# A change to a kernel

A Trainium2 kernel in raw Bass. Each change is traced through the code before it is run; then its result is given, and at the end why.

## The inputs

From the reference program:

~~~python
D_MODEL = 1024
BATCH = 1
SEQ = 1024
DEPTH = 2
DEC_BATCH = 8
DEC_SEQ = 4
PAST_LEN = 2048
PAGE_SIZE = 128
N_A_LAYERS = DEPTH // 2
N_B_LAYERS = DEPTH - N_A_LAYERS
GLA_HEADS = 4
GLA_DK = D_MODEL // (2 * GLA_HEADS)
GLA_DV = D_MODEL // GLA_HEADS
GLA_QK = GLA_HEADS * GLA_DK
GLA_VD = GLA_HEADS * GLA_DV
GLA_GATE_RANK = 16
GLA_GATE_TAU = 16.0
GLA_CHUNK = 64
GLA_SPLITS = (GLA_QK, 2 * GLA_QK, 2 * GLA_QK + GLA_VD, 2 * GLA_QK + 2 * GLA_VD)
GLA_IN = 2 * GLA_QK + 2 * GLA_VD + GLA_GATE_RANK
ATT_HEAD_DIM = 64
ATT_HEADS = D_MODEL // ATT_HEAD_DIM
ATT_KV_HEADS = max(1, ATT_HEADS // 8)
ATT_GROUP = ATT_HEADS // ATT_KV_HEADS
D_ATT = ATT_HEADS * ATT_HEAD_DIM
KV_W = ATT_KV_HEADS * ATT_HEAD_DIM
WINDOW = 128
WIN_BUF = min(WINDOW, PAST_LEN)
N_BUCKETS = 32
MAX_DISTANCE = 128
D_FF = 2816
CONV_W = 3
EPS = 1e-6
kernel_name = 'yoco_gla_swa_sink_convffn_step'
_drawn_inputs = setup_inputs
def setup_inputs(seed: int = 0) -> dict:
    key = jax.random.key(seed)
    keys = list(jax.random.split(key, 32))
    def nrm(shape, scale):
        return scale * jax.random.normal(keys.pop(), shape, jnp.float32)
    def gain(shape):
        return 1.0 + 0.05 * jax.random.normal(keys.pop(), shape, jnp.float32)
    out = {}
    out['x_prompt'] = nrm((BATCH, SEQ, D_MODEL), 1.0)
    out['x_sample'] = nrm((DEC_BATCH, DEC_SEQ, D_MODEL), 1.0)
    out['state_gla'] = nrm((N_A_LAYERS, DEC_BATCH, GLA_HEADS, GLA_DK, GLA_DV), 0.5)
    out['cache_conv'] = nrm((DEPTH, DEC_BATCH, CONV_W - 1, D_FF), 1.0)
    out['cache_k_win'] = nrm((DEC_BATCH, WIN_BUF, ATT_KV_HEADS, ATT_HEAD_DIM), 1.0)
    out['cache_v_win'] = nrm((DEC_BATCH, WIN_BUF, ATT_KV_HEADS, ATT_HEAD_DIM), 1.0)
    out['g_mix_pre'] = gain((DEPTH, D_MODEL))
    out['g_mix_post'] = gain((DEPTH, D_MODEL))
    out['g_ffn_pre'] = gain((DEPTH, D_MODEL))
    out['g_ffn_post'] = gain((DEPTH, D_MODEL))
    out['w_in_a'] = nrm((N_A_LAYERS, D_MODEL, GLA_IN), D_MODEL ** -0.5)
    out['w_gate_up'] = nrm((N_A_LAYERS, GLA_GATE_RANK, GLA_QK), GLA_GATE_RANK ** -0.5)
    out['b_gate'] = nrm((N_A_LAYERS, GLA_QK), 0.1)
    out['g_gla_out'] = gain((N_A_LAYERS, GLA_DV))
    out['w_out_a'] = nrm((N_A_LAYERS, GLA_VD, D_MODEL), GLA_VD ** -0.5)
    out['g_kv'] = gain((D_MODEL,))
    out['w_kv'] = nrm((D_MODEL, 2 * KV_W), D_MODEL ** -0.5)
    out['rel_bias'] = nrm((N_BUCKETS, ATT_HEADS), 0.5)
    out['w_q_b'] = nrm((N_B_LAYERS, D_MODEL, D_ATT), D_MODEL ** -0.5)
    out['sinks'] = nrm((N_B_LAYERS, ATT_HEADS), 0.5)
    out['w_o_b'] = nrm((N_B_LAYERS, D_ATT, D_MODEL), D_ATT ** -0.5)
    out['w_up'] = nrm((DEPTH, D_MODEL, 2 * D_FF), D_MODEL ** -0.5)
    out['conv_w'] = nrm((DEPTH, CONV_W, D_FF), CONV_W ** -0.5)
    out['conv_b'] = nrm((DEPTH, D_FF), 0.02)
    out['w_down'] = nrm((DEPTH, D_FF, D_MODEL), D_FF ** -0.5)
    return out
def setup_inputs(seed=0):
    import zlib
    import numpy as np
    out = dict(_drawn_inputs(seed))
    spreads = {}
    factors = {'sinks': 8.0, 'conv_b': 3.24}
    for name, (base, spread) in spreads.items():
        noise = np.random.default_rng([zlib.crc32(name.encode()), seed]).standard_normal(out[name].shape)
        drawn = base * np.exp(spread * noise) if base else spread * noise
        out[name] = __import__('jax').numpy.asarray(drawn.astype(out[name].dtype))
    for name, factor in factors.items():
        out[name] = (out[name] * factor).astype(out[name].dtype)
    return out
~~~

## The kernel

This version passes the check below. Parts that the changes do not touch are left out, as marked.

~~~python
import math
from contextlib import ExitStack
import numpy as np
import concourse.bass as bass
from concourse import mybir
fp32 = mybir.dt.float32
fp32r = mybir.dt.float32r
bf16 = mybir.dt.bfloat16
ALU = mybir.AluOpType
ACT = mybir.ActivationFunctionType
AX = mybir.AxisListType
P = 128
# ... lines 13 to 52 left out
HB = HP // WIN
# ... lines 54 to 58 left out
def weight_order():
# ... lines 60 to 106 left out
    def att():
        def query(q):
            X, p = divmod(q, 8)
            put(("aq", X, p), W_M1 + HW * (p // 4) + p % 4)
        def downs(k):
            X, d = divmod(k, 4)
# ... lines 113 to 134 left out
def build(nc, wall, xT, gains, ffnpar, wgate, state, kcT, vc, ck, cv, onehot, masks, smask, bmask,
# ... lines 136 to 143 left out
    with ctx:
# ... lines 145 to 158 left out
        AH = [place(f"act_hi{X}", [P, KT, WX[X]], fp32r) for X in range(2)]
# ... lines 160 to 203 left out
        S = place("gstate", [P, H, DV])
# ... lines 205 to 253 left out
        PS = ctx.enter_context(nc.psum_tensor("banks", [P, 8, 512], fp32))
# ... lines 255 to 307 left out
        ACTS = tally([(i, kind, X) for i, kinds in enumerate((("pre",), ("pre",), ("kv", "mix"), ("pre",)))
# ... lines 309 to 311 left out
        PRE_G = {(0, "pre"): G_MIX_PRE, (1, "pre"): G_FFN_PRE, (2, "kv"): G_KV, (2, "mix"): G_MIX_PRE + 8,
# ... lines 313 to 351 left out
        def project(pe, X, b, c, bank, full, ks=range(KT)):
# ... lines 353 to 387 left out
        def act_square(act, i, kind, X, m):
# ... lines 389 to 391 left out
            elif kind == "post":
                act.wait_ge(dn_add, dn_end(LAST[i, X]))
                before = (1, "pre", 0) if (i, X) == (1, 1) else None
                prior = {(1, 0): (0, "pre", 1), (1, 1): (1, "pre", 0), (2, 0): (1, "pre", 1), (2, 1): (2, "mix", 0),
                         (3, 0): (2, "mix", 1), (3, 1): (3, "pre", 0), (4, 0): (3, "pre", 1), (4, 1): None}[i, X]
# ... lines 397 to 400 left out
            elif i:
# ... lines 402 to 461 left out
        def dve_norm(dve, i, kind, X, m):
            a = ACTS[i, kind, X]
            dve.wait_ge(rs_done, NORMS[i, "kv" if kind == "mix" else kind, X])
            if m:
                dve.wait_ge(al_done, 2 * a - 1)
            elif kind == "mix":
                dve.wait_ge(al_done, 2 * a - 2)
            for n in range(KH):
                last = nc.vector.scalar_tensor_tensor(NM[X][:, n], ACC[X][:, m * KH + n], col(PRE_G[i, kind] + m * KH + n),
                                                      RS[X][:], ALU.mult, ALU.mult)
            last.then_inc(nm_done, 1)
        def act_hi(act, i, kind, X, m):
            a = ACTS[i, kind, X]
            if kind == "mix":
                act.wait_ge(kv_full, KVF[X, 1, len(CHUNKS[X]) - 1])
            act.wait_ge(nm_done, 2 * a - 1 + m)
            nc.scalar.activation(AH[X][:, part(m)], NM[X][:], ACT.Copy).then_inc(ah_done, 1)
# ... lines 479 to 486 left out
        def act_step(act, i, X, step, bank):
            if step in (0, 1):
                act_square(act, i, "post", X, step)
            elif step == 2:
                act_rstd(act, i, "post", X, bank)
                act_h_load(act, i, X, 0)
            elif step == 3:
# ... lines 494 to 499 left out
            elif step == 6:
                act_rstd(act, i, kind, X, bank)
            elif step in (7, 8):
                act_hi(act, i, kind, X, step - 7)
        def dve_step(dve, i, X, step, pairs=(0, 1)):
# ... lines 505 to 507 left out
            elif step in (2, 3):
                dve_post(dve, i, X, step - 2, pairs)
            elif step in (4, 5):
                dve_fold(dve, i, kind, X, step - 4)
            elif step in (6, 7):
                dve_norm(dve, i, kind, X, step - 6)
        def pe_step(pe, i, X, step, bank):
            if step == 2:
                pe_sum(pe, i, "post", X, bank)
            elif step == 6:
# ... lines 518 to 531 left out
        def gla_step(table, u, place_):
            X, h = divmod(u, H)
# ... lines 534 to 538 left out
        def pe_gla(pe):
# ... lines 540 to 573 left out
            def turn(u):
                X, h = divmod(u, H)
# ... lines 576 to 582 left out
                def level(s):
# ... lines 584 to 586 left out
                    elif u:
# ... lines 588 to 596 left out
                def by_token():
                    pe.wait_ge(v_ev_, VR[u, 1, len(CHUNKS[X]) - 1])
                    if u in SUMS_AT:
                        pe.wait_ge(ms_done, NORMS[SUMS_AT[u]])
                    for i in range(HB + X):
                        n = CH if i < HB else SAMP
                        for d in range(2):
                            last = nc.tensor.transpose(PS[0:n, i // 2, (i % 2) * DV + d * P:(i % 2) * DV + (d + 1) * P],
                                                       O[:, d, i * CH:i * CH + n], ident[:])
                    last.then_inc(vt_full, 1)
# ... lines 607 to 666 left out
                by_token()
# ... lines 668 to 732 left out
        def dve_gla(dve):
# ... lines 734 to 821 left out
            def turn(u):
                X, h = divmod(u, H)
# ... lines 824 to 930 left out
        def act_gla(act):
# ... lines 932 to 993 left out
            def turn(u):
                X, h = divmod(u, H)
# ... lines 996 to 1073 left out
                elif u == 0:
# ... lines 1075 to 1152 left out
        def dve_ffn(dve, f):
            l, X = divmod(f, 2)
# ... lines 1155 to 1212 left out
            for t in range(FT):
# ... lines 1214 to 1216 left out
                if f == 1 and t in (11, 13):
                    dve_norm(dve, 2, "mix", 0, (t - 11) // 2)
# ... lines 1219 to 1225 left out
                if t % 2 == 0 and t:
                    adds(t // 2 - 1)
                lo(t)
            adds(FG - 1)
        def act_ffn(act, f):
            l, X = divmod(f, 2)
            n = len(CHUNKS[X])
            W, cv = WX[X], (HP, HUW - 2)[X]
            if X == 0:
                act.wait_ge(dn_full, DN[f, 0])
                act.wait_ge(fp_in, 16 * l + 16)
                act.wait_ge(u0_set, l + 1)
            def bias(t):
                T_, U, C = FT * f + t, UB[:, t % 2], CB[:, t % 2]
                for c, (o, w_) in enumerate(CHUNKS[X]):
                    act.wait_ge(u_full, TILE[f, t, c])
                    if c == 0 and T_ >= 2:
                        act.wait_ge(cn, T_ - 1)
                    bank = t % 2 if n == 1 else c
                    end = min(o + w_, HP)
                    last = nc.scalar.activation(U[:, 2 + o:2 + end], PS[:, bank, 0:end - o], ACT.Copy)
                    if o + w_ > HP:
                        last = nc.scalar.activation(U[:, HUP:HUW].rearrange("p (b s) -> p b s", s=2 + LS)[:, :, 2:2 + LS],
                                                    PS[:, bank, end - o:w_].rearrange("p (b s) -> p b s", s=LS), ACT.Copy)
                    last.then_inc(u_ev, 1)
                round_after(act, ("u", f, t))
                act.wait_ge(u_ev, TILE[f, t, n - 1])
                if X:
                    act.wait_ge(pre, FT * l + t + 1)
                if t >= 2:
                    act.wait_ge(h_made, TILE[f, t - 2, n - 1])
                elif X:
                    act.wait_ge(h_made, TILE[f - 1, FT - 2 + t, 0])
                nc.scalar.activation(C[:, 0:cv], U[:, 2:2 + cv], ACT.Identity, bias=PAR[:, t, 19:20],
                                     scale=PAR[:, t, 18:19]).then_inc(cb, 1)
            def gelu(t):
                C = CB[:, t % 2]
                act.wait_ge(cv2, FT * f + t + 1)
                nc.scalar.activation(C[:, 0:cv], C[:, 0:cv], ACT.Gelu_apprx_tanh).then_inc(gl, 1)
            def hi(t):
                act.wait_ge(h_made, TILE[f, t, n - 1])
                nc.scalar.activation(HH[:, t % 2, 0:W], HF[:, t % 2, 0:W], ACT.Copy).then_inc(hh, 1)
            def downs_done(g):
                act.wait_ge(dn_full, dn_end((f, g)))
                for t in range(2):
                    round_after(act, ("d", f, g, t))
            for t in range(FT):
                bias(t)
                if f == 1 and t == 11:
                    for x, dst in ((0, KTT), (1, VTT)):
                        act.wait_ge(kv_full, KVF[0, x, 0])
                        nc.scalar.activation(dst[:, 0:HP], PS[:, 6 + x, 0:HP], ACT.Copy).then_inc(kv_ev, 1)
                        round_after(act, ("kv", 0, x))
                act.wait_ge(val_full, TILE[f, t, n - 1])
                round_after(act, ("val", f, t))
                if f == 1 and t == 13:
                    act.wait_ge(kt_full, 1)
                    nc.scalar.activation(VTOK[:, 0:HB].rearrange("p a n -> p (a n)"), PS[:, 6], ACT.Copy).then_inc(kt_ev, 1)
                gelu(t)
                if t % 2 == 0 and t:
                    downs_done(t // 2 - 1)
                hi(t)
                step = ACT_STEPS.get(t)
                if step is not None and (step < 4 or f < 3):
                    act_step(act, *FFN_PASS[f], step, 6)
                if f == 1 and t in (11, 13):
                    act_hi(act, 2, "mix", 0, (t - 11) // 2)
                if f == 3 and t == 5:
                    act_y_store(act, 0)
            downs_done(FG - 1)
        def act_y_store(act, X):
            for m in range(2):
                act.wait_ge(ha_done, 2 * POSTS[4, X] - 1 + m)
                for c, a, b, o in SEGS[X]:
                    act.dma_start(yT[c, :, part(m), a:b], ACC[X][:, part(m), o:o + b - a]).then_inc(y_out, 16)
        NIT, PAIRS, WINDOWS = 16 * HB, 16, 8
        def it_of(g):
            q, i = divmod(g, HB)
            X = q // 8
            return X, q, i, HB * X + i, (WIN if g % (8 * HB) % HB == 0 and X == 0 else 0)
# ... lines 1306 to 1316 stand in the diff
            def query(q, ks):
                X, p = divmod(q, 8)
                pe.wait_ge(w_lo, BLK["aq", X, p] + 1)
                for c in range(len(CHUNKS[X])):
                    if ks is not SECOND and q:
                        k = (q - 1) // 2
                        if c == 0 or q != 8:
                            pe.wait_ge(q_ev, AQ[0, 7, 0] if q == 8 else AQ[X, p, c] - len(CHUNKS[X]))
                        if q == 7:
                            pe.wait_ge(kt_ev, 3)
                        if q == 8 and c:
                            pe.wait_ge(dn_add, dn_end(group(1)))
                        if q >= 9 and q % 2 and c:
                            pe.wait_ge(dn_add, dn_end(group(k - 2)))
                        if q >= 11 and q % 2 and c == 0:
                            pe.wait_ge(xsa, 3 * (k - 5) + 3)
                            if q >= 13:
                                pe.wait_ge(ms_done, NORMS[3, "post" if q == 13 else "pre", 0])
                    project(pe, X, BLK["aq", X, p], c, 5 + c, q_full, ks)
            def scores(g):
                X, q, i, blk, x0 = it_of(g)
                if i == 0:
                    pe.wait_ge(q_ev, AQ[X, q % 8, len(CHUNKS[X]) - 1])
                    if g in (0, NIT // 2):
                        pe.wait_ge(kg_in[X], 16 * 2 * NKV)
                if g:
                    pe.wait_ge(sa, g)
                for e in range(2):
                    x = slice(64 * e, 64 * e + 64)
                    last = nc.tensor.matmul(PS[:, e, x0:2 * WIN], Q1[x, q % 2, i * WIN:(i + 1) * WIN],
                                            KG[x, q % 8 // 4, (blk - 1) * WIN + x0:(blk + 1) * WIN], start=True, stop=True)
                last.then_inc(sf, 1)
            def transposed(g):
                X, q, i, blk, x0 = it_of(g)
                pe.wait_ge(sc, g + 1)
                if g >= 2:
                    pe.wait_ge(te, g - 1)
                for e in range(2):
                    for k in range(x0 // WIN, 2):
                        m = 2 * e + k
                        last = nc.tensor.transpose(PS[:, 2 + g % 2, m * P:(m + 1) * P], EX[:, g % 2, e, k * WIN:(k + 1) * WIN],
                                                   ident[:])
                last.then_inc(tf, 1)
            def values(g):
                X, q, i, blk, x0 = it_of(g)
                pe.wait_ge(te, g + 1)
                if g >= 2 and g % 2 == 0:
                    pe.wait_ge(xl, g // 2)
                    if X and g % 8 == 2:
                        pe.wait_ge(xsa, 3 * (g // 8 - 4) + 1)
                o, n = WIN * (g % 2), HD * (q % 8 // 4)
                for e in range(2):
                    for k in range(x0 // WIN, 2):
                        last = nc.tensor.matmul(PS[64 * e:64 * e + 64, 4, o:o + WIN], VTOK[:, blk - 1 + k, n:n + HD],
                                                PT[:, g % 2, 2 * e + k], start=(k == x0 // WIN), stop=(k == 1))
                last.then_inc(of, 1)
            def downs(k, units):
                _, X, d = group(k)
                for t in range(2):
                    pe.wait_ge(w_lo, BLK["ao", X, d, t] + 1)
                if units[0] == 0:
                    pe.wait_ge(xl, 4 * k + 4)
                    if X:
                        pe.wait_ge(xol, d + 1)
                    if k == 0:
                        pe.wait_ge(ms_done, NORMS[2, "kv", 1])
                    elif k == 1:
                        pe.wait_ge(kv_ev, KVF[1, 1, 1])
                    else:
                        pe.wait_ge(q_ev, AQ[1, min(2 * k - 4, 7), 1])
                for m in units:
                    down_unit(pe, X, group(k), m, [BLK["ao", X, d, t] for t in range(2)],
                              [OH1[:, (2 * k + t) % 3] for t in range(2)], [OL1[:, (2 * k + t) % 3] for t in range(2)],
                              6 + m % 2, 2)
            def keys_values(x, m):
                pe.wait_ge(al_done, 2 * ACTS[2, "kv", 1] - 1 + m)
                pe.wait_ge(w_lo, BLK["kv", 1, x] + 1)
                pe.wait_ge(dn_add, dn_end(group(0)))
                for c in range(2):
                    if x:
                        pe.wait_ge(kv_ev, KVF[1, 0, c])
                    project(pe, 1, BLK["kv", 1, x], c, 6 + c, kv_full, (FIRST, SECOND)[m])
            def by_token(r):
                pe.wait_ge(kv_ev, KVF[1, 1, 1])
                pe.wait_ge(q_ev, AQ[0, 6, 0])
                pe.wait_ge(kt_ev, 1 + r)
                tiles = [(VTT, i) for i in range(HB)] if r == 0 else [(VTT, HB), (KTT, HB - 1), (KTT, HB)]
                for x, (src, i) in enumerate(tiles):
                    n = P if i < HB else SAMP
                    last = nc.tensor.transpose(PS[0:n, 5, x * P:(x + 1) * P], src[:, i * P:i * P + n], ident[:])
                last.then_inc(kt_full, 1)
            def s_query(d, e):
                return QS[64 * e:64 * e + 64, 2 * d % 4:2 * d % 4 + 2].rearrange("p t m -> p (t m)")
            def s_scores(d, half):
                if half:
                    pe.wait_ge(xsa, 3 * d + 2)
                else:
                    pe.wait_ge(kc_in, 32 * (d // 2) + 32)
                    pe.wait_ge(q_ev, AQ[1, min(2 * d + 2, 7), 1])
                for e in range(2):
                    x = slice(64 * e, 64 * e + 64)
                    last = nc.tensor.matmul(PS[x, 5, :], s_query(d, e),
                                            KCG[x, 4 * half:4 * half + 4].rearrange("p b k -> p (b k)"), start=True, stop=True)
                last.then_inc(xsf, 1)
            def s_new(d):
                pe.wait_ge(qs_ev, 2 * d + 2)
                for e in range(2):
                    x = slice(64 * e, 64 * e + 64)
                    last = nc.tensor.matmul(PS[x, 4, 2 * WIN:2 * WIN + SAMP], s_query(d, e), KG[x, d // 2, SEQ:T],
                                            start=True, stop=True)
                last.then_inc(xsn, 1)
            def s_transposed(d, r):
                pe.wait_ge(xsc, d + 1)
                if r:
                    pe.wait_ge(xte, 3 * d + r)
                elif d:
                    pe.wait_ge(dn_add, dn_end(group(d + 3)))
                else:
                    pe.wait_ge(dn_add, dn_end(group(3)))
                for b in range(4 * r, 4 * r + 4) if r < 2 else ():
                    last = nc.tensor.transpose(PS[:, 7, b % 4 * P:(b % 4 + 1) * P], SX[:, b * WIN:(b + 1) * WIN], ident[:])
                if r == 2:
                    last = nc.tensor.transpose(PS[0:SAMP, 7, 0:P], SX[:, SEQ:T], ident[:])
                last.then_inc(xtf, 1)
            def s_values(d):
                pe.wait_ge(xte, 3 * d + 3)
                pe.wait_ge(vc_in, 16 * (d // 2) + 16)
                for e in range(2):
                    y = slice(64 * e, 64 * e + 64)
                    for b in range(NB):
                        nc.tensor.matmul(PS[y, 7, 0:2 * SAMP], VCG[:, b], PX[:, b, y], start=(b == 0), stop=False)
                    last = nc.tensor.matmul(PS[y, 7, 0:2 * SAMP], VTOK[0:SAMP, 8, HD * (d // 2):HD * (d // 2) + HD], PXN[:, y],
                                            start=False, stop=True)
                last.then_inc(xof, 1)
            pe.wait_ge(al_done, 2 * ACTS[2, "mix", 0])
# ... lines 1452 to 1459 stand in the diff
                if w < 2 and k < 8:
                    query(2 * k + 1, (FIRST, SECOND)[w])
                elif w < 4 and k < 7:
                    if k == 3 and w == 2:
                        pe.wait_ge(al_done, 2 * ACTS[2, "mix", 1])
                    query(2 * k + 2, (FIRST, SECOND)[w - 2])
                if k == 2 and w < 4:
                    keys_values(w // 2, w % 2)
                if 2 <= s < NIT + 2:
                    transposed(s - 2)
# ... lines 1470 to 1481 stand in the diff
                    if w < 3 and d:
                        s_transposed(d - 1, w)
# ... lines 1484 to 1490 stand in the diff
        def dve_att(dve):
            rest_after(dve, ("aq", 0, 0))
            dve.wait_ge(a_c_in, 16 * 3)
            def biased(g):
                X, q, i, blk, x0 = it_of(g)
                u, r = g % 2, g % 8
                if i < 2:
                    if g >= 2:
                        dve.wait_ge(es, g - 1)
                    p = q % 8
                    nc.vector.tensor_copy(SS[:, u, :, 2 * WIN:NBW], SINK[:, 2 * p:2 * p + 2].unsqueeze(2)).then_inc(sk, 1)
                if i == 0:
                    dve.wait_ge(bi_in[q % 2], 32 * (q // 2) + 32)
                dve.wait_ge(sf, g + 1)
                if g >= 2:
                    dve.wait_ge(es, g - 1)
                nc.vector.tensor_tensor(SS[:, u, :, x0:2 * WIN], PS[:, 0:2, x0:2 * WIN],
                                        BI[:, q % 2, :, x0:],
                                        ALU.add).then_inc(sa, 1)
                dve.wait_ge(sa, g + 1)
                dve.wait_ge(sk, 2 * q + min(i, 1) + 1)
                nc.vector.tensor_reduce(ST[:, r, 0:2], SS[:, u, :, x0:], AX.X, ALU.max).then_inc(mx, 1)
                dve.wait_ge(mx, g + 1)
                nc.vector.tensor_scalar(ST[:, r, 2:4], ST[:, r, 0:2], -1.0, None, ALU.mult).then_inc(mm_, 1)
            def divided(g):
                dve.wait_ge(es, g + 1)
                nc.vector.reciprocal(ST[:, g % 8, 6:8], ST[:, g % 8, 4:6]).then_inc(rc, 1)
            def lo(g):
                X, q, i, blk, x0 = it_of(g)
                x = slice((i - 1) * WIN, (i + 1) * WIN)
                dve.wait_ge(xh, g // 2 + 1)
                nc.vector.tensor_tensor(OL1[:, q % 3, x], PS[:, 4, 0:2 * WIN], OH1[:, q % 3, x].bitcast(fp32),
                                        ALU.subtract).then_inc(xl, 1)
            def adds(k, units):
                X = k // 4
                if k % 4 == 0 and units[0] == 0:
                    dve.wait_ge(h_out[X], 32)
                for m in units:
                    down_add(dve, X, group(k), m, 6 + m % 2, k % 4 == 0)
            def s_new(d):
                dve.wait_ge(xsn, d + 1)
                dve.wait_ge(sb_in[d % 2], 64 * (d // 2) + 64)
                if d:
                    dve.wait_ge(xtf, 3 * d)
                nc.vector.tensor_tensor(SX[:, SEQ:T].rearrange("p (b k) -> p b k", b=NB),
                                        PS[:, 4, 2 * WIN:2 * WIN + SAMP].rearrange("p (b k) -> p b k", b=NB),
                                        SBC[:, d % 2, WIN:WIN + LS].unsqueeze(1).broadcast_to([P, NB, LS]), ALU.add).then_inc(xsa, 1)
            def s_add(d, half):
                dve.wait_ge(xsf, 2 * d + half + 1)
                nc.vector.tensor_tensor(SX[:, 512 * half:512 * half + 512].rearrange("p (b k) -> p b k", b=4),
                                        PS[:, 5].rearrange("p (b k) -> p b k", b=4),
                                        SBC[:, d % 2, 0:WIN].unsqueeze(1).broadcast_to([P, 4, WIN]), ALU.add).then_inc(xsa, 1)
            def s_masked(d):
                dve.wait_ge(xsa, 3 * d + 3)
                nc.vector.tensor_tensor(SX[:, 0:SEQ].rearrange("p (b k) -> p b k", b=NB),
                                        SX[:, 0:SEQ].rearrange("p (b k) -> p b k", b=NB), bc(BM4[:], WIN), ALU.add)
                nc.vector.tensor_tensor(SX[:, SEQ:T], SX[:, SEQ:T], SM4[:], ALU.add).then_inc(xsb, 1)
            def s_max(d):
                dve.wait_ge(xsb, d + 1)
                nc.vector.tensor_reduce(SST[:, 0:1], SX[:], AX.X, ALU.max).then_inc(xmx, 1)
                dve.wait_ge(xmx, 3 * d + 1)
                nc.vector.tensor_tensor(SST[:, 0:1], SST[:, 0:1], SKS[:, d:d + 1], ALU.max).then_inc(xmx, 1)
                dve.wait_ge(xmx, 3 * d + 2)
                nc.vector.tensor_tensor(SST[:, 2:3], SKS[:, d:d + 1], SST[:, 0:1], ALU.subtract)
                nc.vector.tensor_scalar(SST[:, 1:2], SST[:, 0:1], -1.0, None, ALU.mult).then_inc(xmx, 1)
            def s_scaled(d):
                dve.wait_ge(xex, d + 1)
                nc.vector.tensor_tensor(SST[:, 4:5], SST[:, 4:5], SST[:, 5:6], ALU.add).then_inc(xrc, 1)
                dve.wait_ge(xrc, 2 * d + 1)
                nc.vector.reciprocal(SST[:, 6:7], SST[:, 4:5]).then_inc(xrc, 1)
                dve.wait_ge(xrc, 2 * d + 2)
                nc.vector.tensor_scalar(SX[:], SX[:], SST[:, 6:7], None, ALU.mult).then_inc(xsc, 1)
            def s_lo(d):
                dve.wait_ge(xoh, d + 1)
                for t in range(2):
                    slot = (2 * (d + 4) + t) % 3
# ... lines 1567 to 1577 stand in the diff
                    biased(s)
                if w == 2 and k < 8:
                    rest_after(dve, ("aq", (2 * k + 1) // 8, (2 * k + 1) % 8))
                    if k == 2:
                        rest_after(dve, ("kv", 1, 0))
                elif w == 4 and k < 7:
                    rest_after(dve, ("aq", (2 * k + 2) // 8, (2 * k + 2) % 8))
                    if k == 2:
                        rest_after(dve, ("kv", 1, 1))
                elif w == 0 and k >= 2:
                    for t in range(2):
                        rest_after(dve, ("ao", (k - 2) // 4, (k - 2) % 4, t))
                if w >= 4 and 1 <= k < 8:
                    units = len(down_units((k - 1) // 4)) // 4
                    adds(k - 1, range((w - 4) * units, (w - 3) * units))
                if d >= 0:
                    if w == 0 and d:
                        s_scaled(d - 1)
# ... lines 1596 to 1602 stand in the diff
                        s_masked(d)
                    elif w == 7:
# ... lines 1605 to 1612 stand in the diff
        def act_att(act):
            act.wait_ge(cn_out, 16)
            def query(q):
                X, p = divmod(q, 8)
                if q >= 2:
                    act.wait_ge(sf, HB * (q - 1))
                for c, (o, w_) in enumerate(CHUNKS[X]):
                    act.wait_ge(q_full, AQ[X, p, c])
                    if X and c:
                        if p >= 4:
                            act.wait_ge(xsf, 2 * ((p - 4) // 2) + 2)
                        nc.scalar.activation(QS[:, p % 4], PS[:, 5 + c, w_ - SAMP:w_], ACT.Copy, scale=HD ** -0.5).then_inc(qs_ev, 1)
                    nc.scalar.activation(Q1[:, q % 2, o:o + w_], PS[:, 5 + c, 0:w_], ACT.Copy, scale=HD ** -0.5).then_inc(q_ev, 1)
                round_after(act, ("aq", X, p))
            def exps(g):
                X, q, i, blk, x0 = it_of(g)
                u, r = g % 2, g % 8
                act.wait_ge(mm_, g + 1)
                if g >= 2:
                    act.wait_ge(tf, g - 1)
                for e in range(2):
                    last = nc.scalar.activation(EX[:, u, e, x0:], SS[:, u, e, x0:], ACT.Exp, bias=ST[:, r, 2 + e:3 + e],
                                                accum_out=ST[:, r, 4 + e:5 + e])
                last.then_inc(es, 1)
            def scaled(g):
                X, q, i, blk, x0 = it_of(g)
                act.wait_ge(rc, g + 1)
                for e in range(2):
                    x = EX[:, g % 2, e, x0:2 * WIN]
                    last = nc.scalar.activation(x, x, ACT.Copy, scale=ST[:, g % 8, 6 + e:7 + e])
                last.then_inc(sc, 1)
            def turned(g):
                X, q, i, blk, x0 = it_of(g)
                u = g % 2
                act.wait_ge(tf, g + 1)
                if g >= 2:
                    act.wait_ge(of, g - 1)
                if x0:
                    nc.scalar.activation(PT[:, u, 1:4:2], PS[:, 2 + u].rearrange("p (m q) -> p m q", q=P)[:, 1:4:2],
                                         ACT.Copy).then_inc(te, 1)
                else:
                    nc.scalar.activation(PT[:, u].rearrange("p m q -> p (m q)"), PS[:, 2 + u], ACT.Copy).then_inc(te, 1)
            def hi(g):
                X, q, i, blk, x0 = it_of(g)
                x = slice((i - 1) * WIN, (i + 1) * WIN)
                act.wait_ge(of, g + 1)
                if q >= 3:
                    act.wait_ge(dn_full, dn_end(group((q - 3) // 2)))
                nc.scalar.activation(OH1[:, q % 3, x], PS[:, 4, 0:2 * WIN], ACT.Copy).then_inc(xh, 1)
            def keys_values(x):
                for c, (o, w_) in enumerate(CHUNKS[1]):
                    act.wait_ge(kv_full, KVF[1, x, c])
                    if x == 0 and c == 0:
                        act.wait_ge(kg_in[0], 16 * 2 * NKV)
                        act.wait_ge(kt_full, 1)
                    nc.scalar.activation((KTT, VTT)[x][:, o:o + w_], PS[:, 6 + c, 0:w_], ACT.Copy).then_inc(kv_ev, 1)
                round_after(act, ("kv", 1, x))
            def by_token(r):
                act.wait_ge(kt_full, 2 + r)
                if r == 0:
                    nc.scalar.activation(VTOK[:, HB:2 * HB].rearrange("p a n -> p (a n)"), PS[:, 5], ACT.Copy).then_inc(kt_ev, 1)
                else:
                    nc.scalar.activation(VTOK[0:SAMP, 8], PS[0:SAMP, 5, 0:P], ACT.Copy)
                    nc.scalar.activation(KTOK[:, 0], PS[:, 5, P:2 * P], ACT.Copy)
                    nc.scalar.activation(KTOK[0:SAMP, 1], PS[0:SAMP, 5, 2 * P:3 * P], ACT.Copy).then_inc(kt_ev, 1)
            def s_exps(d):
                act.wait_ge(xmx, 3 * d + 3)
                nc.scalar.activation(SX[:], SX[:], ACT.Exp, bias=SST[:, 1:2], accum_out=SST[:, 4:5])
                nc.scalar.activation(SST[:, 5:6], SST[:, 2:3], ACT.Exp).then_inc(xex, 1)
            def s_turned(d, r):
                act.wait_ge(xtf, 3 * d + r + 1)
                if d and r == 0:
                    act.wait_ge(xof, d)
                if r < 2:
                    nc.scalar.activation(PX[:, 4 * r:4 * r + 4].rearrange("p b n -> p (b n)"), PS[:, 7], ACT.Copy).then_inc(xte, 1)
                else:
                    nc.scalar.activation(PXN[:], PS[0:SAMP, 7, 0:P], ACT.Copy).then_inc(xte, 1)
            def s_hi(d):
                act.wait_ge(xof, d + 1)
                act.wait_ge(dn_full, dn_end(group(d + 3)))
                for t in range(2):
                    last = nc.scalar.activation(OH1[:, (2 * (d + 4) + t) % 3, HP:WM], PS[:, 7, SAMP * t:SAMP * t + SAMP], ACT.Copy)
                last.then_inc(xoh, 1)
            def downs_done(k):
                act.wait_ge(dn_full, dn_end(group(k)))
# ... lines 1698 to 1705 stand in the diff
                if 1 <= s <= NIT:
                    scaled(s - 1)
                if s < NIT:
                    exps(s)
                if 2 <= s < NIT + 2:
                    turned(s - 2)
                if w == 1 and k < 8:
# ... lines 1713 to 1724 stand in the diff
                    elif w < 3 and d:
                        s_turned(d - 1, w)
                    elif w == 3 and d:
# ... lines 1728 to 1735 stand in the diff
                sp.wait_ge(sa, HB * (q - 1))
            for e in range(2):
                sp.dma_start(BI[:, q % 2, e], bass.AP(r_dram.tensor, (2 * (q % 8) + e) * (P * RL) + (WIN - 1),
                                                      [[RL - 1, P], [1, 2 * WIN]])).then_inc(bi_in[q % 2], 16)
        def sp_sample_bias(sp, d):
            if d >= 2:
                sp.wait_ge(xsa, 3 * (d - 2) + 3)
            for t in range(2):
                for e in range(2):
                    y = 64 * e + 32 * t
                    sp.dma_start(SBC[y:y + 32, d % 2], bass.AP(r_dram.tensor, (4 * d + 2 * t + e) * (P * RL) + (WIN - 1),
                                                               [[0, NB], [RL - 1, LS], [1, WIN + LS]])).then_inc(sb_in[d % 2], 16)
        def sp_keys(sp, X):
            sp.wait_ge(kv_ev, KVF[X, 0, len(CHUNKS[X]) - 1])
            for n in range(NKV):
                for e in range(2):
                    sp.dma_start(KG[64 * e:64 * e + 64, n, HALF[X][0]:HALF[X][0] + WX[X]],
                                 KTT[64 * n:64 * n + 64, 0:WX[X]]).then_inc(kg_in[X], 16)
        def sp_windows(sp):
            sp.wait_ge(kt_ev, 3)
            sp.dma_start(vwin_p, VTOK[:, 7]).then_inc(kw_out, 16)
            sp.dma_start(kwin_p, KTOK[:, 0]).then_inc(kw_out, 16)
            for dst, tile, old in ((vwin_s, VTOK[0:SAMP, 8], cv), (kwin_s, KTOK[0:SAMP, 1], ck)):
                for b in range(NB):
                    sp.dma_start(dst[b, WIN - LS:WIN], tile[b * LS:(b + 1) * LS]).then_inc(kw_out, 16)
                sp.dma_start(dst[:, 0:WIN - LS], old[:, LS:WIN]).then_inc(kw_out, 16)
        def sp_key_cache(sp, n):
            if n:
                sp.wait_ge(xsf, 4 * n)
            for e in range(2):
                sp.dma_start(KCG[64 * e:64 * e + 64], kcT[64 * n:64 * n + 64]).then_inc(kc_in, 16)
        def sp_value_cache(sp, n):
            if n:
                sp.wait_ge(xof, 2 * n)
            sp.dma_start(VCG[:], vc[:, :, 64 * n:64 * n + 64]).then_inc(vc_in, 16)
        def sp_rest(sp):
            for b in range(BLK["u", 0, 0], NW):
                w_load(sp, b)
                name = names[b]
                if name in (("u", 0, 1), ("u", 2, 1)):
                    l = name[1] // 2
                    sp.wait_ge(dn_full, DN[2 * l, 0])
                    if l:
                        sp.wait_ge(cn_out, 16)
                    sp.dma_start(PAR[:], ffnpar[l]).then_inc(fp_in, 16)
                elif name == ("u", 1, 14):
                    sp_keys(sp, 0)
                elif name == ("aq", 0, 2):
                    sp.wait_ge(cn, FT * 2)
                    sp.dma_start(conv_new[0], CN[:]).then_inc(cn_out, 16)
                    sp.wait_ge(dn_full, dn_end((1, FG - 1)))
                    sp.wait_ge(rb_out, 16)
                    sp_bias(sp, 0)
                    sp_bias(sp, 1)
                    for dst, src in ((BM4, bmask4), (SM4, smask4), (SKS, sinks[1, :, 0:2 * NKV])):
                        sp.dma_start(dst[:], src).then_inc(a_c_in, 16)
                elif name == ("aq", 0, 5):
                    sp_bias(sp, 2)
                    sp_bias(sp, 3)
                elif name == ("ao", 0, 1, 0):
                    sp_bias(sp, 5)
                    sp_keys(sp, 1)
                elif name in BIAS_AFTER:
                    sp_bias(sp, BIAS_AFTER[name])
                if name == ("aq", 1, 1):
                    sp_windows(sp)
                elif name == ("aq", 1, 2):
                    sp.wait_ge(kg_in[1], 16 * 2 * NKV)
                    sp.wait_ge(kw_out, 16 * 20)
                    sp_key_cache(sp, 0)
                    sp_value_cache(sp, 0)
                    sp_sample_bias(sp, 0)
                    sp_sample_bias(sp, 1)
                elif name == ("aq", 1, 5):
                    sp_sample_bias(sp, 2)
                elif name == ("ao", 1, 1, 1):
                    sp_key_cache(sp, 1)
                    sp_sample_bias(sp, 3)
                elif name == ("ao", 1, 2, 1):
                    sp_value_cache(sp, 1)
# ... lines 1816 to 1859 left out
        def _(dve):
# ... lines 1861 to 1868 left out
            for m in range(2):
                dve_norm(dve, 0, "pre", 0, m)
# ... lines 1871 to 1882 left out
        def _(act):
# ... lines 1884 to 1889 left out
            act_hi(act, 0, "pre", 0, 0)
            w_round(act, 2)
            act_hi(act, 0, "pre", 0, 1)
# ... lines 1893 to 2020 left out
~~~

## The check

Each version is built for the chip and then run in the instruction-level simulator with its race detector on. The run must end, and the outputs must be finite and agree with the reference within bounds. A version can fail by a data race, a semaphore race, a deadlock, NaN or inf, wrong values, a read of memory that it has not written, or a refusal by the build. The simulator fills memory that was never written with NaN and refuses most reads of bytes that still belong to an earlier tile. The race detector takes semaphore waits and drains, with what follows from them, as order. Queue order serves between TensorE's matmuls and transposes, except in the row-tile case below; on another engine it does not order a compute instruction's write after an earlier compute instruction's read, whatever the distance. It also counts as data races, when nothing orders them, two engines on one PSUM bank and 32-partition quadrant, reads included; two matmuls from different row tiles of one tiling mode into one bank and quadrant; and two Pool instructions in which different Q7 cores both read or both write the same 16 partitions, the cores being counted from each operand's start partition. A wait on an engine's compute instruction covers its earlier compute instructions. Most reads of SBUF or PSUM bytes last written under another tensor's name are refused, padding included.

## Change 1, to the kernel above

~~~diff
--- before.py
+++ after.py
@@ -1306,11 +1306,11 @@
         def group(k):
             return ("att", k // 4, k % 4)
         ACT_AT = {0: 0, 1: 1, 3: 2, 5: 3, 7: 4, 9: 5, 11: 6, 13: 7, 15: 8,
-                  40: 0, 42: 1, 47: 2, 49: 3, 51: 4, 53: 5, 55: 6, 57: 7, 59: 8}
+                  41: 0, 43: 1, 48: 2, 50: 3, 52: 4, 54: 5, 56: 6, 58: 7, 60: 8}
         DVE_AT = {1: (0,), 2: (1,), 4: (2, (0,)), 5: (2, (1,)), 6: (3,), 8: (4,), 10: (5,), 12: (6,), 14: (7,),
-                  41: (0,), 43: (1,), 48: (2, (0,)), 49: (2, (1,)), 50: (3, (0,)), 51: (3, (1,)), 52: (4,), 54: (5,), 56: (6,), 58: (7,)}
-        PE_AT = {3: 2, 11: 6, 47: 2, 55: 6}
-        SUM_BANK = {3: 6, 11: 6, 47: 5, 55: 5}
+                  42: (0,), 44: (1,), 49: (2, (0,)), 50: (2, (1,)), 51: (3, (0,)), 52: (3, (1,)), 53: (4,), 55: (5,), 57: (6,), 59: (7,)}
+        PE_AT = {3: 2, 11: 6, 48: 2, 56: 6}
+        SUM_BANK = {3: 6, 11: 6, 48: 5, 56: 5}
         def pass_at(s):
             return (2, 1) if s < NIT // 2 else (3, 0)
         def pe_att(pe):
@@ -1452,8 +1452,8 @@
             pe.wait_ge(dn_add, dn_end((1, FG - 1)))
             query(0, ALL)
             pe.wait_ge(kt_ev, 1)
-            for s in range(NIT + 4):
-                k, w = divmod(s, 8)
+            for s in range(NIT + 5):
+                k, w = divmod(s - 1, 8)
                 d = k - 4
                 if s < NIT:
                     scores(s)
@@ -1470,12 +1470,12 @@
                 if w >= 4 and 1 <= k < 8:
                     units = len(down_units((k - 1) // 4)) // 4
                     downs(k - 1, range((w - 4) * units, (w - 3) * units))
-                if d >= 0 and w == 4 and d < 4:
+                if d >= 0 and w == 3 and d < 4:
                     s_new(d)
                 if 3 <= s < NIT + 3:
                     values(s - 3)
-                if s in (20, 22):
-                    by_token((s - 20) // 2)
+                if s in (21, 23):
+                    by_token((s - 21) // 2)
                 if d >= 0:
                     if w in (4, 5) and d < 4:
                         s_scores(d, w - 4)
@@ -1484,7 +1484,7 @@
                     if w == 3 and d:
                         s_values(d - 1)
                 if s in PE_AT:
-                    if s >= 47:
+                    if s >= 48:
                         pe.wait_ge(xsa, 3 * d + 3)
                     pe_step(pe, *pass_at(s), PE_AT[s], SUM_BANK[s])
             downs(7, range(len(down_units(1))))
@@ -1567,11 +1567,13 @@
                     last = nc.vector.tensor_tensor(OL1[:, slot, HP:WM], PS[:, 7, SAMP * t:SAMP * t + SAMP],
                                                    OH1[:, slot, HP:WM].bitcast(fp32), ALU.subtract)
                 last.then_inc(xol, 1)
-            for s in range(NIT + 4):
-                k, w = divmod(s, 8)
+            for s in range(NIT + 5):
+                k, w = divmod(s - 1, 8)
                 d = k - 4
                 if s >= 4 and s % 2 == 1:
                     lo(s - 4)
+                if d >= 0 and w == 4:
+                    s_new(d)
                 if 1 <= s <= NIT:
                     divided(s - 1)
                 if s < NIT:
@@ -1596,7 +1598,6 @@
                     elif w == 3 and d:
                         s_lo(d - 1)
                     elif w == 5:
-                        s_new(d)
                         s_add(d, 0)
                     elif w == 6:
                         s_add(d, 1)
@@ -1605,8 +1606,8 @@
                         s_max(d)
                 if s in DVE_AT:
                     dve_step(dve, *pass_at(s), *DVE_AT[s])
-                if s in (18, 21):
-                    dve_norm(dve, 2, "mix", 1, (s - 18) // 3)
+                if s in (19, 22):
+                    dve_norm(dve, 2, "mix", 1, (s - 19) // 3)
             adds(7, range(len(down_units(1))))
             for t in range(2):
                 rest_after(dve, ("ao", 1, 3, t))
@@ -1698,8 +1699,8 @@
                 for t in range(2):
                     round_after(act, ("ao", k // 4, k % 4, t))
             query(0)
-            for s in range(NIT + 4):
-                k, w = divmod(s, 8)
+            for s in range(NIT + 5):
+                k, w = divmod(s - 1, 8)
                 d = k - 4
                 if s >= 4 and s % 2 == 1:
                     hi(s - 4)
@@ -1713,12 +1714,12 @@
                     query(2 * k + 1)
                 elif w == 3 and k < 7:
                     query(2 * k + 2)
-                elif w == 7 and k:
+                elif w == 7 and k > 0:
                     downs_done(k - 1)
                 if k == 2 and w in (1, 3):
                     keys_values(w // 2)
-                if s in (20, 22):
-                    by_token((s - 20) // 2)
+                if s in (21, 23):
+                    by_token((s - 21) // 2)
                 if d >= 0:
                     if w == 7:
                         s_exps(d)
@@ -1728,8 +1729,8 @@
                         s_hi(d - 1)
                 if s in ACT_AT:
                     act_step(act, *pass_at(s), ACT_AT[s], SUM_BANK.get(s))
-                if s in (20, 22):
-                    act_hi(act, 2, "mix", 1, (s - 20) // 2)
+                if s in (21, 23):
+                    act_hi(act, 2, "mix", 1, (s - 21) // 2)
             downs_done(7)
         def sp_bias(sp, q):
             if q >= 2:
~~~

### Trace

1. Hunks in order.
 - `ACT_AT`, `DVE_AT`, `PE_AT`, `SUM_BANK`: keys from 40 up move by one. They drive the (3, 0) pass and sum bank 5; keys up to 15 stay.
 - PE loop: `range(NIT + 5)`, `divmod(s - 1, 8)`. Queries, keys, downs and sample work move a step later (banks 5, 6, 7).
 - PE `s_new` at `w == 3`; `by_token` at 21, 23.
 - PE guard becomes `s >= 48`.
 - DVE loop: same shift, and `s_new(d)` at `w == 4`, placed after `lo` and before `divided`.
 - DVE: the old `s_new` call leaves `w == 5`; mix norms at 19, 22.
 - ACT loop: same shift; `k > 0` replaces `k`; `by_token` and `act_hi` at 21, 23.

2. Ends of the loops. `by_token` has four 128-column tiles filling a bank and `BI` comes in per-pair rows; SEQ 1024 in two halves with WIN 128 gives HB = 4 and NIT = 64. At s = 0, k = -1 and w = 7. On PE, `w < 2` and `w < 4` fail and `1 <= k` fails. On DVE, w 2, 4 and 0 fail. On ACT, `elif w == 7 and k > 0` fails for k = -1, where the old `and k` would have called `downs_done(-2)`. At s = 68, k = 8 and w = 3, the same last pair as before. `values(s - 3)` stops at s = 66, `lo` and `hi` take odd s up to 67, g = 63. No index escapes.

3. Do scores still find their query? `query(2k+1)` runs on PE at s = 8k+1, 8k+2, and ACT evacuates it at 8k+2; `scores(8k+4)` waits `q_ev`. `query(2k+2)` runs at 8k+3, 8k+4, evacuated at ACT 8k+4, needed at 8k+8. ACT's `act.wait_ge(sf, HB * (q - 1))` for q = 2k+2 wants scores through 8k+3, already issued. Both close. For k = 0 query 1 is evacuated at s = 2 and used at 4.

4. Do the downs keep their order against the unmoved `hi` and `lo`? `downs(0)` now runs at s = 13..16. It needs `xl` 4, which `lo(7)` gives at s = 11. `hi(13)` (q = 3) on ACT at s = 17 waits `dn_full` of group 0, given by PE at s = 16. In general g = 8j+13 sits at s = 8j+17 against downs ending at 8j+16. The last is `hi(61)` at 65 against `downs(6)` at 61..64. The margin is gone but no cycle: PE at 8j+16 needs the adds of earlier units, and DVE's `biased` and ACT's `scaled` of the step before.

5. Banks 6 and 7 around the unmoved first pass. The sum at s = 11 uses bank 6; `downs(0)` at 13 waits `ms_done` for (2, kv, 1). `keys_values` at s = 17..20 waits `dn_add` of group 0, whose adds end at DVE s = 16. ACT copies keys at 18 and values at 20; PE's x = 1 at 19 waits `kv_ev` of x = 0. `downs(1)` at 21 waits `KVF[1, 1, 1]`. `query(8)` at 27 waits `al_done` for mix 1, made from `act_hi` at 21 and 23. The norm at 22 waits the first half's `al_done`, begun by ACT at 21; `act_hi` waits `kv_full`, issued by s = 20. Closed.

6. Bank 5: `by_token(0)` at 21 waits `q_ev` of query 6 (ACT s = 20). `by_token(1)` at 23 waits `kt_ev` 2 (ACT 21), and query 7 at s = 25 waits `kt_ev` 3 (ACT 23). Sample scores run at 8K+5 and 8K+6, the adds at DVE 8K+6 and 8K+7. The next odd query, at 8K+9, waits `xsa` 3d+3. The sum at s = 48 has k = 5, w = 7, d = 1 and waits `xsa` 6, reached at DVE s = 47; at 56 d = 2, `xsa` 9, at 55. Query 13 at 49 and query 15 at 57 wait `ms_done`. Order holds.

7. Bank 4 is the delicate one: can `s_new` now meet `hi`, `lo` or `values` there? The PSUM page of the Trainium skill says any two of the three engines on one bank and quadrant collide, reads included. PE `s_new` is at w = 3, s = 8K+4, the same absolute step as before, after `values(8K)`, which waited `xl` 4K, so every earlier read has ended. DVE `s_new` is at s = 8K+5, right after `lo(8K+1)`, which waited `xh`; so ACT's read is over. ACT's next read, `hi(8K+3)`, needs `of` from `values(8K+3)`. PE's next write, `values(8K+2)` at s = 8K+5, has g % 8 = 2 and takes `pe.wait_ge(xsa, 3 * (g // 8 - 4) + 1)`, exactly the DVE `s_new`. For d = 0: PE 36, DVE 37, `values(34)` at 37. Moving the DVE call without PE staying at 8K+4 would have broken this; it did not move.

8. Inputs of that `s_new`: `qs_ev` 2d+2 comes from query 2K+1, ACT 8K+2. `xtf` 3d comes from `s_transposed(d-1, 2)` at PE 8K+3, protecting `SX[:, SEQ:T]`; `s_scaled(d-1)` was at DVE 8K+1. The `xsa` sequence stays new, half 0, half 1. Call range: w = 4 with k = 8 would be s = 69, outside the loop.

9. Sample tail: `s_max` at DVE 8K+8, `s_exps` at ACT 8K+8, scaled at 8K+9, transposes at 8K+9..11, `s_values`, `s_hi`, `s_lo` at 8K+12, `downs(k-1)` at 8K+13 waiting `xol`. For d = 3 the end is 68, and `downs(7)` follows the loop. `s_transposed(d, 0)` waits the adds that end at 8K+8. Closed.

10. The (3, 0) pass: `adds(3)` now ends at s = 40, and the ACT square starts at 41. Its later steps all move together: norm at 57 and 59, `act_hi` at 58 and 60.

11. Can SP stall, as biases did not move but weights did? `biased(4q)` needs bias q. `rest_after` on DVE sat at 8k, 8k+2, 8k+4, after `biased` of that step; now it sits at 8k+1, 8k+3, 8k+5. No rest crosses a multiple of 4, so the same rests precede each bias. ACT rounding moves past `exps(8k+4)` and `exps(8k)`, yet each rest that depends on it was already past that `biased`. The wait inside `w_load`, the ring depth and `BIAS_AFTER` are left out.

12. SP's own waits: `xsa` 3 moves from 38 to 39 and `xsa` 6 from 46 to 47, both short of 40 and 48. `xsf` 4 comes at PE 46. `xof` 2 moves from 51 to 52: PE reaches `s_values(1)` in step 52 needing only `sa` 52, from `biased(51)`, so a bias for step 52 queued behind it is still released. No cycle.

13. Weighing: no printed wait is left unmet and no bank pair unordered. The riskiest access is the DVE read of bank 4 in `s_new`, closed by `xh` through `lo` before it and by the `xsa` wait in `values` after it. The remaining doubt is the unseen weight ring. The forecast is a pass.

Verdict before the run: it passes the check (chance of passing: 85 in 100).

### Result

The version passed the check. It also gave the right result on a Trainium2 chip.

## Why change 1 passed

A near version failed with a data race:

~~~text
PsumBankConflict: PSUM bank conflict (core 0): DVE READ(banks) and the earlier PE WRITE(banks) both use PSUM bank 4, partitions 0-31, and nothing orders them: the earlier instruction is PE instruction #8649 and engine DVE is only synchronized with PE instructions through #8647.
Prior Instruction I-20469 :  PE Matmult out=[dt.float32@banks_set+2176:[[4096, 64], [1, 128]]] in=[dt.float32@probs_t_105_set+640:[[1024, 128], [1, 128]], dt.float32@v_tok_109_set+640:[[1152, 128], [1, 64]]] start_tensor_calc=False stop_tensor_calc=True tile_size=(128, 64) tile_position=(0, 0) 
[cut]
~~~

From that version to this one:

~~~diff
--- before.py
+++ after.py
@@ -1573,4 +1573,6 @@
                 if s >= 4 and s % 2 == 1:
                     lo(s - 4)
+                if d >= 0 and w == 4:
+                    s_new(d)
                 if 1 <= s <= NIT:
                     divided(s - 1)
@@ -1594,9 +1596,6 @@
                     if w == 0 and d:
                         s_scaled(d - 1)
-                    elif w == 3:
-                        if d:
-                            s_lo(d - 1)
-                        if d < 4:
-                            s_new(d)
+                    elif w == 3 and d:
+                        s_lo(d - 1)
                     elif w == 5:
                         s_add(d, 0)
~~~

The delicate place is the DVE `s_new` read of `PS[:, 4, 2 * WIN:2 * WIN + SAMP]`. In step s = 8K+4 the PE runs its `s_new` and then, with no wait on DVE between them, `values(8K+1)`, which writes bank 4 at column offset 128. The semaphore `xsn` covers only the PE instructions up to `s_new`.

The near version called DVE `s_new` at `w == 3`, in that same even step, where no `lo` runs. The message fits exactly: `banks_set+2176` is 4·512+128, so an odd g. `v_tok` offset 640 is block 5, so X = 1, i = 1. DVE was ordered through #8647 (likely the `s_new` matmul that increments `xsn`), and #8649 is then the second matmul of `values`.

In this version DVE `s_new` stands at `w == 4`, directly after `lo(8K+1)`. That waits `dve.wait_ge(xh, g // 2 + 1)`, and `hi` waits `act.wait_ge(of, g + 1)`, so `values(8K+1)` is complete. Afterwards `pe.wait_ge(xsa, 3 * (g // 8 - 4) + 1)` holds `values(8K+2)` back. The earlier kernel had the same `lo` ahead of its call at old `w == 5`.

The deciding rule is one bank and quadrant for one engine at a time, reads included; the PSUM page and the message agree.

The trace in hindsight. The forecast was right. Step 7 decided it: it named bank 4, the `xh` wait in `lo` before the DVE read and the `xsa` wait in `values` after it. It drew from `xh` only "so ACT's read is over" and left out the matter the near run exposes: `values(8K+1)` follows `s_new` on PE in step 8K+4, and the same `xh` wait, through `of`, orders that write too.

Step 11 rested in part on left-out lines, the `w_load` wait, the ring depth and `BIAS_AFTER`; the run settles that doubt, as no stall occurred.

To carry over. When a read of a shared PSUM bank is moved between steps of a software pipeline, check every other TensorE write to that bank issued after the producer, not only the producer's own semaphore, and name the wait that covers the last of them.
